# A change to a kernel

A Trainium2 kernel in raw Bass. Each change is traced through the code before it is run; then its result is given, and at the end why.

## The inputs

From the reference program:

~~~python
D_MODEL = 1024
BATCH = 1
SEQ = 256
DEPTH = 2
HEAD_DIM = 64
ROPE_THETA = 10000.0
RMS_EPS = 1e-6
ATTN_HEADS = 8
ATTN_WIDTH = ATTN_HEADS * HEAD_DIM
MOBA_BLOCK = 256
MOBA_TOPK = 3
MOBA_QUERY_CHUNK = 16
NEG_INF = -1e30
CONV_WIDTH = 512
CONV_GROUPS = 8
CONV_KERNEL = 3
RET_HEADS = 4
RET_QK_WIDTH = RET_HEADS * HEAD_DIM
RET_V_DIM = 2 * HEAD_DIM
RET_V_WIDTH = RET_HEADS * RET_V_DIM
RET_CHUNK = 128
N_BRANCHES = 3
IN_PROJ_WIDTH = 3 * ATTN_WIDTH + 3 * CONV_WIDTH + 2 * RET_QK_WIDTH + 2 * RET_V_WIDTH + N_BRANCHES * D_MODEL
D_FF = 3584
N_EXPERTS = 8
TOP_K = 2
D_FF_EXPERT = 3584
N_DENSE = (DEPTH + 1) // 2
N_MOE = DEPTH // 2
kernel_name = "hybrid_moba_shortconv_retention_moe_block"
_drawn_inputs = setup_inputs
def setup_inputs(seed: int = 0) -> dict:
    key = jax.random.key(seed)
    ks = jax.random.split(key, 20)
    f32 = jnp.float32
    def nrm(k, shape, scale):
        return jax.random.normal(k, shape, f32) * scale
    def gain(k, shape):
        return 1.0 + 0.02 * jax.random.normal(k, shape, f32)
    return {
        "x": nrm(ks[0], (BATCH, SEQ, D_MODEL), 1.0),
        "mix_norm_w": gain(ks[1], (DEPTH, D_MODEL)),
        "w_in": nrm(ks[2], (DEPTH, D_MODEL, IN_PROJ_WIDTH), D_MODEL ** -0.5),
        "conv_w": nrm(ks[3], (DEPTH, CONV_KERNEL, CONV_WIDTH), CONV_KERNEL ** -0.5),
        "conv_b": nrm(ks[4], (DEPTH, CONV_WIDTH), 0.01),
        "ret_norm_w": gain(ks[5], (DEPTH, RET_V_WIDTH)),
        "w_br_attn": nrm(ks[6], (DEPTH, ATTN_WIDTH, D_MODEL), ATTN_WIDTH ** -0.5),
        "w_br_conv": nrm(ks[7], (DEPTH, CONV_WIDTH, D_MODEL), CONV_WIDTH ** -0.5),
        "w_br_ret": nrm(ks[8], (DEPTH, RET_V_WIDTH, D_MODEL), RET_V_WIDTH ** -0.5),
        "w_out": nrm(ks[9], (DEPTH, D_MODEL, D_MODEL), D_MODEL ** -0.5),
        "ffn_norm_w": gain(ks[10], (DEPTH, D_MODEL)),
        "dense_w_gate": nrm(ks[11], (N_DENSE, D_MODEL, D_FF), D_MODEL ** -0.5),
        "dense_w_up": nrm(ks[12], (N_DENSE, D_MODEL, D_FF), D_MODEL ** -0.5),
        "dense_w_down": nrm(ks[13], (N_DENSE, D_FF, D_MODEL), D_FF ** -0.5),
        "moe_router": nrm(ks[14], (N_MOE, D_MODEL, N_EXPERTS), D_MODEL ** -0.5),
        "moe_w_gate": nrm(ks[15], (N_MOE, N_EXPERTS, D_MODEL, D_FF_EXPERT), D_MODEL ** -0.5),
        "moe_w_up": nrm(ks[16], (N_MOE, N_EXPERTS, D_MODEL, D_FF_EXPERT), D_MODEL ** -0.5),
        "moe_w_down": nrm(ks[17], (N_MOE, N_EXPERTS, D_FF_EXPERT, D_MODEL), D_FF_EXPERT ** -0.5),
        "final_norm_w": gain(ks[18], (D_MODEL,)),
    }
def setup_inputs(seed=0):
    import zlib
    import numpy as np
    out = dict(_drawn_inputs(seed))
    spreads = {}
    factors = {}
    for name, (base, spread) in spreads.items():
        noise = np.random.default_rng([zlib.crc32(name.encode()), seed]).standard_normal(out[name].shape)
        drawn = base * np.exp(spread * noise) if base else spread * noise
        out[name] = __import__('jax').numpy.asarray(drawn.astype(out[name].dtype))
    for name, factor in factors.items():
        out[name] = (out[name] * factor).astype(out[name].dtype)
    return out
~~~

## The kernel

This version passes the check below. Parts that the changes do not touch are left out, as marked.

~~~python
from contextlib import ExitStack
import numpy as np
import concourse.bass as bass
from concourse import mybir
F32 = mybir.dt.float32
F32R = mybir.dt.float32r
BF16 = mybir.dt.bfloat16
I32 = mybir.dt.int32
U32 = mybir.dt.uint32
ALU = mybir.AluOpType
ACT = mybir.ActivationFunctionType
AX_X = mybir.AxisListType.X
P = 128
DEPTH = 2
SEQ = 256
D = 1024
KT = D // P
HEAD = 64
EPS = 1e-6
ATTN_HEADS = 8
RET_HEADS = 4
BR_W = 512
BT = BR_W // P
FF = 3584
FCH = FF // 512
NEXP = 8
# ... lines 27 to 32 stand in the diff
BR_ATTN, BR_CONV, BR_RET, OUT_PROJ = 22, 28, 32, 36
CONST_PARTS = (("ident", 128), ("cos", 128), ("sin", 128), ("decay", 512), ("xi", 256), ("zeta", 4),
               ("iota", 128), ("before", 128), ("ones", 128))
CONST_AT = {}
CONST_W = 0
for _name, _w in CONST_PARTS:
    CONST_AT[_name] = (CONST_W, CONST_W + _w)
    CONST_W += _w
def shape_constants():
    c = np.zeros((P, CONST_W), np.float32)
    def put(name, a):
        lo, hi = CONST_AT[name]
        c[:a.shape[0], lo:hi] = a
    inv_freq = (1.0 / (np.float32(10000.0) ** (np.arange(0, HEAD, 2, dtype=np.float32) / HEAD))).astype(np.float32)
    ang = np.arange(SEQ, dtype=np.float32)[:, None] * inv_freq[None, :]
    cos, sin = np.cos(ang), np.sin(ang)
    tokens = lambda a: a.reshape(2, P, HEAD).transpose(1, 0, 2).reshape(P, 2 * HEAD)
    put("cos", tokens(np.concatenate([cos, cos], 1)))
# ... lines 51 to 57 left out
    xi = np.exp((n + 1)[None, :] * log_g[:, None])
    put("xi", np.repeat(xi.reshape(2, 2, P), HEAD, axis=1).reshape(2, P, P).transpose(1, 0, 2).reshape(P, 2 * P))
# ... lines 60 to 69 left out
    def __init__(self, sem, per_layer=0):
        self.sem, self.per_layer = sem, per_layer
    def wait(self, eng, k, layer=0):
# ... lines 73 to 75 left out
        self.sem, self.eng, self.n = sem, eng, 0
# ... lines 77 to 80 left out
def hybrid_trunk_kernel(nc, x, mix_norm_w, w_in, conv_w, conv_b, ret_norm_w, w_br_attn, w_br_conv,
# ... lines 82 to 85 left out
    with ctx:
        at = [(nc.sbuf_base + 31) // 32 * 32]
        def place(name, shape, dt):
            size = int(np.prod(shape[1:])) * (2 if dt == BF16 else 4)
            t = nc.alloc_sbuf_tensor_at(name, shape, dt, offset=at[0])
            at[0] += (size + 31) // 32 * 32
            return t
        raw = place("raw", [P, RAW, UNIT], F32)
# ... lines 94 to 105 stand in the diff
        router = place("router", [P, KT, NEXP], F32)
        rt = place("rt", [P, KT, 2 * NEXP], F32R)
        region = at[0]
        xT_hi = place("xT_hi", [P, KT, SEQ], F32R)
        xT_lo = place("xT_lo", [P, KT, SEQ], F32R)
        after_xT = at[0]
        ret_qk = place("ret_qk", [P, 2, 512], F32)
        gates_at = at[0]
        qT = place("qT", [P, BT, SEQ], F32)
        kT = place("kT", [P, BT, SEQ], F32)
        v_at = at[0]
        v_attn = place("v_attn", [P, 2, BR_W], F32)
# ... lines 118 to 122 left out
        yC_lo = place("yC_lo", [P, BT, SEQ], F32R)
        uT = place("uT", [P, BT, SEQ + 2], F32)
        rqT = place("rqT", [P, 2, SEQ], F32)
        rkT = place("rkT", [P, 2, SEQ], F32)
        rqxT = place("rqxT", [P, 2, P], F32)
        kzeta = place("kzeta", [P, 4 * HEAD], F32)
        state = place("state", [P, 2 * P], F32)
# ... lines 130 to 135 stand in the diff
        decayed = probsT[:].rearrange("p a b -> p (a b)")[:, 0:1024]
        squares = probs[:].rearrange("p a b -> p (a b)")[:, 0:1024]
        conv = wide[:, 0, :].rearrange("p (c t) -> p c t", c=BT)
        conv_c = wide[:, 1, :].rearrange("p (c t) -> p c t", c=BT)
        at[0] = after_xT
        dn_act = place("dn_act", [P, 2, 512], F32)
        dn_sil = place("dn_sil", [P, 2, 512], F32)
        dnT_hi = place("dnT_hi", [P, 4, SEQ], F32R)
        dnT_lo = place("dnT_lo", [P, 4, SEQ], F32R)
# ... lines 145 to 160 stand in the diff
        top_f = place("top_f", [P, 2, NEXP], F32)
        first = place("first", [P, 2, NEXP], F32)
        second = place("second", [P, 2, NEXP], F32)
        chosen = place("chosen", [P, 2, NEXP], F32)
        share = place("share", [P, 2, NEXP], F32)
        slot_of = place("slot_of", [P, 2, NEXP], F32)
# ... lines 167 to 173 stand in the diff
            return cst[0:rows, lo:hi]
        ident = const("ident")
        def sem(name):
            return ctx.enter_context(nc.semaphore(name))
        def signal(name, per_layer=0):
            return Signal(sem(name), per_layer)
        x_in = [sem("x_in0"), sem("x_in1")]
        norm_w_in = sem("norm_w_in")
# ... lines 182 to 187 stand in the diff
        spare_set = sem("spare_set")
        zeros_set = sem("zeros_set")
        pads_set = sem("pads_set")
        masks_cast = sem("masks_cast")
        chan_ps = sem("chan_ps")
        chan_set = sem("chan_set")
# ... lines 194 to 244 left out
        hidden_ready = sem("hidden_ready")
# ... lines 246 to 248 left out
        ex_silu = sem("ex_silu")
        exT_ps = sem("exT_ps")
        exT_hi_ready = sem("exT_hi_ready")
# ... lines 252 to 274 left out
        res_final = sem("res_final")
        out_ready = sem("out_ready")
        out_stored = sem("out_stored")
        MIX0 = (0, MIX_UNITS + FFN_UNITS)
        DENSE0 = MIX_UNITS
        MOE0 = 2 * MIX_UNITS + FFN_UNITS
# ... lines 281 to 296 stand in the diff
        def _(sp):
            for t in range(2):
# ... lines 299 to 309 stand in the diff
                return w[bass.ds(row, 2 * P), :].rearrange("(k p) n -> p k n", p=P)
            def load_mixer(layer):
                n = MIX0[layer]
                for c, chunk in enumerate(CHUNKS):
                    if layer == 0 and c == 1:
                        sp.dma_start(chan_rows[0:8, :], ret_norm_w.rearrange("l (c p) -> (l c) p", p=P)).then_inc(params_in, 16)
                        sp.dma_start(chan_rows[8:32, :], conv_w.rearrange("l j (c p) -> (l j c) p", p=P))\
                                .then_inc(params_in, 16)
                        sp.dma_start(chan_rows[32:40, :], conv_b.rearrange("l (c p) -> (l c) p", p=P)).then_inc(params_in, 16)
                        sp.dma_start(probs[:, 0, :], masks).then_inc(params_in, 16)
                        sp.dma_start(router[:], moe_router[0].rearrange("(k p) e -> p k e", p=P)).then_inc(params_in, 16)
                    for half in range(2):
                        load(n, wide_unit(w_in[layer], half * 512, chunk * 512))
                        n += 1
                    if c in (10, 12, 13):
                        w = {10: w_br_attn, 12: w_br_conv, 13: w_br_ret}[c]
                        for h in range(2):
                            load(n, deep_unit(w[layer], h * 2 * P))
                            n += 1
                for h in range(4):
                    load(n, deep_unit(w_out[layer], h * 2 * P))
                    n += 1
            load_mixer(0)
            gate, up, down = dense_w_gate[0], dense_w_up[0], dense_w_down[0]
            for h in range(2):
                load(DENSE0 + h, wide_unit(gate, h * 512, 0))
            with sp.Fori(0, 6) as i:
                for h in range(2):
                    load(DENSE0 + 2 + h, wide_unit(up, h * 512, i * 512), i)
                for h in range(2):
                    load(DENSE0 + 4 + h, wide_unit(gate, h * 512, i * 512 + 512), i)
                for h in range(2):
                    load(DENSE0 + 6 + h, deep_unit(down, i * 512 + h * 2 * P), i)
            for h in range(2):
                load(DENSE0 + 38 + h, wide_unit(up, h * 512, (FCH - 1) * 512))
            for h in range(2):
                load(DENSE0 + 40 + h, deep_unit(down, (FCH - 1) * 512 + h * 2 * P))
            load_mixer(1)
            gate = moe_w_gate[0].rearrange("e k f -> (e k) f")
# ... lines 349 to 369 stand in the diff
            with sp.If(flag > 0):
                load_experts(CROWD0)
            for t in range(2):
                sp.wait_ge(out_ready, t + 1)
                sp.dma_start(out[0, t * P:(t + 1) * P, :], wide[:, t, :]).then_inc(out_stored, 16)
            sp.wait_ge(out_stored, 32)
        @block.gpsimd
        def _(pool):
# ... lines 378 to 381 left out
        def _(pe):
# ... lines 383 to 388 left out
            def wide_unit(j, x_hi, x_lo, kt0, banks, r=0):
                wait_split(pe, j, r)
                s = j % SPLIT
                for k in range(4):
                    cols = slice(k * 512, k * 512 + 512)
                    for t, bank in enumerate(banks):
                        tok = slice(t * P, t * P + P)
                        last = three(ps[:, bank, :], x_hi[:, kt0 + k, tok], x_lo[:, kt0 + k, tok],
                                     w_hi[:, s, cols], w_lo[:, s, cols],
                                     start=(kt0 == 0 and k == 0), stop=(kt0 == 4 and k == 3))
                last.then_inc(unit_used, 1)
            def deep_unit(j, x_hi, x_lo, kt0, banks, start, stop, r=0):
                wait_split(pe, j, r)
                s = j % SPLIT
                for k in range(2):
                    for t, pair in enumerate(banks):
                        tok = slice(t * P, t * P + P)
                        for half, bank in enumerate(pair):
                            cols = slice(k * 1024 + half * 512, k * 1024 + half * 512 + 512)
                            last = three(ps[:, bank, :], x_hi[:, kt0 + k, tok],
                                         x_lo[:, kt0 + k, tok], w_hi[:, s, cols], w_lo[:, s, cols],
                                         start=(start and k == 0), stop=(stop and k == 1))
                last.then_inc(unit_used, 1)
            def channel_unit(j, kt0, bank0):
                wait_split(pe, j, 0)
                s = j % SPLIT
                for k in range(4):
                    for cb in range(4):
                        cols = slice(k * 512 + cb * P, k * 512 + cb * P + P)
                        o = ps[:, bank0 + cb // 2, (cb % 2) * SEQ:(cb % 2) * SEQ + SEQ]
                        last = three(o, w_hi[:, s, cols], w_lo[:, s, cols], xT_hi[:, kt0 + k, :],
                                     xT_lo[:, kt0 + k, :], start=(kt0 == 0 and k == 0 and cb % 2 == 0),
                                     stop=(kt0 == 4 and k == 3))
                last.then_inc(unit_used, 1)
            SUMS, EX_SUMS = ((4, 5), (6, 7)), ((2, 3),)
            BRANCH = ((4, 6), (5, 7))
            def transpose(o, i):
                return nc.tensor.transpose(o, i, ident[0:i.shape[0], 0:i.shape[0]])
# ... lines 427 to 429 left out
            def deep_pair(j, x_hi, x_lo, kt0, banks, r=0):
                wait_split(pe, j + 1, r)
                for t, pair in enumerate(banks):
                    tok = slice(t * P, t * P + P)
                    for u in range(2):
                        s = (j + u) % SPLIT
                        for k in range(2):
                            for half, bank in enumerate(pair):
                                cols = slice(k * 1024 + half * 512, k * 1024 + half * 512 + 512)
                                last = three(ps[:, bank, :], x_hi[:, kt0 + 2 * u + k, tok],
                                             x_lo[:, kt0 + 2 * u + k, tok], w_hi[:, s, cols], w_lo[:, s, cols],
                                             start=False, stop=(u == 1 and k == 1))
                        if t == 1:
                            last.then_inc(unit_used, 1)
# ... lines 444 to 451 left out
            def first_pair(q, j, banks):
                def half_products(u, t):
                    s, tok = (j + u) % SPLIT, slice(t * P, t * P + P)
                    for k in range(4):
                        cols = slice(k * 512, k * 512 + 512)
                        last = three(ps[:, banks[t], :], xT_hi[:, 4 * u + k, tok], xT_lo[:, 4 * u + k, tok],
                                     w_hi[:, s, cols], w_lo[:, s, cols], start=(u == 0 and k == 0),
# ... lines 459 to 473 left out
                half_products(0, 1).then_inc(unit_used, 1)
                half_products(1, 1).then_inc(unit_used, 1)
            def mixer(L):
                base = MIX0[L]
                def attention_scores(g):
                    for odd in range(2):
                        for j in (odd, odd + 2):
                            hp, r = (4 * g + j) // 2, HEAD * odd
                            o = ps[:, 5 + j // 2, odd * SEQ:odd * SEQ + SEQ]
# ... lines 483 to 487 left out
                        if odd == 0:
# ... lines 489 to 511 left out
                def chunk(c, n):
                    for half in range(2):
                        wide_unit(n + half, xT_hi, xT_lo, 4 * half, [2 * (c % 2), 2 * (c % 2) + 1])
# ... lines 515 to 517 left out
                if L == 0:
                    pe.wait_ge(params_in, 16 * 5)
                    transpose(ps[:, 4, 0:40], chan_rows[:, :]).then_inc(chan_ps, 1)
                chunk(2, n + 4)
                rope_done.wait(pe, 2, L)
                for c in range(4):
                    for t in range(2):
                        col = (c % 2) * SEQ + t * P
                        transpose(ps[:, 4 + c // 2, col:col + P], wide[:, t, c * P:c * P + P])
                        last = transpose(ps[:, 6 + c // 2, col:col + P], wide[:, t, 512 + c * P:512 + c * P + P])
# ... lines 528 to 550 left out
                for c in range(2):
                    for t in range(2):
                        col = c * SEQ + t * P
                        transpose(ps[:, 5, col:col + P], ret_qk[:, t, c * P:c * P + P])
                        last = transpose(ps[:, 6, col:col + P], ret_qk[:, t, SEQ + c * P:SEQ + c * P + P])
# ... lines 556 to 560 left out
                for odd in range(2):
                    for h in (odd, odd + 2):
# ... lines 563 to 594 left out
                for c in range(BT):
                    for t in range(2):
                        col = (c % 2) * SEQ + t * P
# ... lines 598 to 634 left out
            def dense():
                first_pair(1, DENSE0, [0, 1])
                open_sums(range(4, 8))
                def turn(i):
                    pe.wait_ge(hidden_ready, i)
                    for k in range(4):
                        for t in range(2):
                            last = transpose(ps[:, 2 + t, k * P:k * P + P], dn_act[:, t, k * P:k * P + P])
                    last.then_inc(dnT_ps, 1)
# ... lines 644 to 657 left out
                pe.wait_ge(dnT_hi_ready, FCH)
                pe.wait_ge(dnT_lo_ready, FCH)
# ... lines 660 to 688 left out
            def experts(base, done):
                gather(done + 1)
                for h in range(2):
                    pe.wait_ge(ex_lo_ready, 2 * done + h + 1)
                    wide_unit(base + h, ex_hi, ex_lo, 4 * h, [0])
                def expert(e, last_one):
# ... lines 695 to 698 left out
                    pe.wait_ge(res_added, e * 2 + (2 * done + 6))
# ... lines 700 to 706 left out
                    def turn(n):
                        pe.wait_ge(hidden_ready, n + FCH)
                        for k in range(4):
                            last = transpose(ps[:, 4, k * P:k * P + P], ex_act[:, k * P:k * P + P])
                        last.then_inc(exT_ps, 1)
                    with pe.Fori(0, 6) as i:
                        v = r + i
                        pe.wait_ge(ex_silu, f + i + 1)
# ... lines 715 to 720 left out
                        for h in range(2):
                            deep_unit(base + 8 + h, exT_hi, exT_lo, 2 * h, EX_SUMS, False, False, v)
                    turn(f + FCH)
                    if not last_one:
                        gather(e + (done + 2))
                    pe.wait_ge(exT_lo_ready, f + FCH)
                    for h in range(2):
                        deep_unit(base + 40 + h, exT_hi, exT_lo, 2 * h, EX_SUMS, False, h == 1, r)
                    if not last_one:
                        pe.wait_ge(ex_lo_ready, e * 2 + (2 * done + 4))
                        for h in range(2):
                            wide_unit(base + FFN_UNITS + h, ex_hi, ex_lo, 4 * h, [0], r)
                    pe.wait_ge(ey_lo_ready, e + (done + 1))
                    pe.wait_ge(put_back_ready, e + (done + 1))
                    for t in range(2):
                        for half in range(2):
                            o, cols = ps[:, 4 + 2 * t + half, :], slice(half * 512, half * 512 + 512)
                            mm(o, put_back[:, t * P:t * P + P], ey_hi[:, cols], start=True, stop=False)
                            last = mm(o, put_back[:, t * P:t * P + P], ey_lo[:, cols], start=False, stop=True)
                        last.then_inc(back_ps, 1)
                with pe.Fori(0, NEXP - 1) as e:
                    expert(e, False)
                expert(NEXP - 1, True)
# ... lines 744 to 750 left out
            experts(MOE0, 0)
            pe.wait_ge(routed, 1)
            flag = pe.value_load(crowded[0:1, 0:1], min_val=0, max_val=1)
            with pe.If(flag > 0):
                experts(CROWD0, NEXP)
        @block.scalar
        def _(act):
# ... lines 758 to 766 left out
            def root(t):
                chain(run(wide[:, t, :], res[:, t, :], ACT.Square, accum_out=stat[:, t:t + 1]))
                run(stat[:, 2 + t:3 + t], stat[:, t:t + 1], ACT.Sqrt, scale=1.0 / D, bias=EPS)\
# ... lines 770 to 772 left out
            def turn_normed(q, t):
                act.wait_ge(normed_ps, 2 * q + t + 1)
                for half in range(2):
                    run(xT_hi[:, 4 * half:4 * half + 4, t * P:t * P + P],
                        ps[:, 2 + 2 * t + half, :].rearrange("p (k t) -> p k t", k=4), ACT.Copy)\
                        .then_inc(xT_hi_ready, 1)
            def cross(q, n):
                split_hi(act, n)
# ... lines 781 to 783 left out
                split_hi(act, n + 1)
# ... lines 785 to 791 left out
                if q < 3:
                    split_hi(act, n + 2)
            def mixer(L):
                base = MIX0[L]
# ... lines 796 to 805 left out
                def turn_probs(g):
                    probsT_ps.wait(act, g + 1, L)
                    run(probsT[:, :, 0:SEQ], ps[:, 5:7, :].rearrange("p b (j q) -> p (b j) q", j=2), ACT.Copy)\
                        .then_inc(probsT_ready0.sem, 1)
                def turn_attention(g):
                    attn_ps.wait(act, g + 1, L)
                    run(yA_hi[:, 2 * g:2 * g + 2, :], ps[:, 4, :].rearrange("p (c t) -> p c t", c=2), ACT.Copy)\
# ... lines 813 to 816 left out
                def turn_merged(half, bank0):
                    for t in range(2):
                        mergedT_ps.wait(act, 2 * half + t + 1, L)
                        run(xT_hi[:, 4 * half:4 * half + 4, t * P:t * P + P],
                            ps[:, bank0 + t, :].rearrange("p (k t) -> p k t", k=4), ACT.Copy).then_inc(mT_hi.sem, 1)
                for m in range(3, MIX_UNITS):
                    act.wait_ge(unit_used, base + m - 2)
                    if m == 6:
                        load_norm_w(2 * L + 1)
                    if m == 4 and L == 0:
                        act.wait_ge(params_in, 16 * 5)
                        run(msk[:], probs[:, 0, :], ACT.Copy).then_inc(masks_cast, 1)
                    if m == 8:
                        run(v_attn[:], ps[:, 0:2, :], ACT.Copy).then_inc(v_copied.sem, 1)
                        qkT_ps.wait(act, 1, L)
                        run(qT[:].rearrange("p c t -> p (c t)"), ps[:, 4:6, :].rearrange("p b n -> p (b n)"),
                            ACT.Copy).then_inc(qT_ready.sem, 1)
                    if m == 10:
                        exps(0)
                    if m == 12:
                        run(v_ret[:], ps[:, 0:2, :], ACT.Copy).then_inc(v_copied.sem, 1)
                    if m == 13:
                        turn_probs(0)
                    if m == 14:
                        run(conv_c.rearrange("p c t -> p (c t)"), ps[:, 2:4, :].rearrange("p b n -> p (b n)"),
                            ACT.Copy).then_inc(conv_c_copied.sem, 1)
# ... lines 843 to 846 left out
                    if m == 18:
                        turn_attention(1)
                        ret_qkT_ps.wait(act, 1, L)
                        run(rqT[:].rearrange("p c t -> p (c t)"), ps[:, 5, :], ACT.Copy).then_inc(rqT_ready.sem, 1)
                        conv_y_ready.wait(act, 1, L)
                        run(yC_hi[:], conv, ACT.Copy).then_inc(conv_hi.sem, 1)
# ... lines 853 to 865 left out
                    if m == 26:
                        ret_yT_ps.wait(act, 1, L)
                        for c in range(BT):
                            last = run(yA_hi[:, c, :], ps[:, c // 2, (c % 2) * SEQ:(c % 2) * SEQ + SEQ], ACT.Copy,
# ... lines 870 to 887 left out
                    split_hi(act, base + m)
            def dense():
                def silu(n):
                    run(dn_sil[:], ps[:, 0:2, :], ACT.Silu).then_inc(dn_silu, 1)
                def turn(i):
                    act.wait_ge(dnT_ps, i)
                    run(dnT_hi[:].rearrange("p k (t n) -> p t k n", t=2),
                        ps[:, 2:4, :].rearrange("p t (k n) -> p t k n", k=4), ACT.Copy).then_inc(dnT_hi_ready, 1)
                split_hi(act, DENSE0 + 3)
                act.wait_ge(unit_used, DENSE0 + 2)
                silu(0)
                split_hi(act, DENSE0 + 4)
                load_norm_w(2)
                with act.Fori(0, 6) as i:
                    split_hi(act, DENSE0 + 5, i)
                    split_hi(act, DENSE0 + 6, i)
                    turn(i + 1)
                    split_hi(act, DENSE0 + 7, i)
                    act.wait_ge(unit_used, i * RAW + (DENSE0 + 6))
                    silu(i + 1)
                    for j in (8, 9, 10):
                        split_hi(act, DENSE0 + j, i)
                split_hi(act, DENSE0 + 41)
                turn(FCH)
            def experts(base, done):
                def take_gathered(n):
                    for half in range(2):
# ... lines 915 to 972 stand in the diff
                act.wait_ge(x_in[t], 16)
                root(t)
            turn_normed(0, 0)
            split_hi(act, 0)
            turn_normed(0, 1)
            split_hi(act, 1)
            split_hi(act, 2)
# ... lines 980 to 982 left out
            cross(2, MIX0[1])
            mixer(1)
            run(rt[:, :, 0:NEXP], router[:], ACT.Copy).then_inc(router_hi, 1)
            cross(3, MOE0)
            for t in range(2):
                act.wait_ge(normed, 7 + t)
                run(tok_hi[:, t, :], wide[:, t, :], ACT.Copy).then_inc(tok_hi_ready, 1)
            act.wait_ge(gap_ready, 1)
            run(prob[:, 2:4], prob[:, 0:2], ACT.Exp).then_inc(gap_exp, 1)
            split_hi(act, MOE0 + 2)
            load_norm_w(4)
            experts(MOE0, 0)
            act.wait_ge(routed, 1)
            flag = act.value_load(crowded[0:1, 0:1], min_val=0, max_val=1)
            with act.If(flag > 0):
                experts(CROWD0, NEXP)
# ... lines 999 to 1002 left out
        def _(dve):
# ... lines 1004 to 1011 left out
            def normalise_tile(q, t):
                dve.wait_ge(root_ready, 2 * q + t + 1)
                rsqrt(stat[:, 4 + t:5 + t], stat[:, 2 + t:3 + t], stat[:, t:t + 1], 1.0 / D, stat[:, 6 + t:7 + t])
# ... lines 1015 to 1024 left out
            def cross(q, n, sums):
# ... lines 1026 to 1028 left out
                split_lo(dve, n)
# ... lines 1030 to 1032 left out
                dve.wait_ge(unit_used, n)
                add_residual(1)
                if q < 3:
                    turn_normed(q, 0)
                    split_lo(dve, n + 1)
                    normalise_tile(q, 1)
                    turn_normed(q, 1)
                    split_lo(dve, n + 2)
# ... lines 1041 to 1044 left out
            def mixer(L):
                base = MIX0[L]
                def rope(k, dst, bank):
                    if k or L:
                        rope_done.wait(dve, k, L)
                    for t in range(2):
                        heads = ps[:, bank + t, :].rearrange("p (h d) -> p h d", h=8)
                        cos = const("cos")[:, t * HEAD:t * HEAD + HEAD]
                        sin = const("sin")[:, t * HEAD:t * HEAD + HEAD]
                        o = dst(t).rearrange("p (h d) -> p h d", h=8)
                        tmp = rope_tmp.rearrange("p (h d) -> p h d", h=8)
                        half = HEAD // 2
                        v.tensor_tensor(o, heads, cos.unsqueeze(1).to_broadcast([P, 8, HEAD]), ALU.mult)
# ... lines 1058 to 1061 left out
                        last = v.tensor_tensor(dst(t), dst(t), rope_tmp, ALU.add)
# ... lines 1063 to 1106 left out
                for m in range(3, MIX_UNITS):
                    dve.wait_ge(unit_used, base + m - 2)
# ... lines 1109 to 1150 left out
                    if m == 18:
# ... lines 1152 to 1161 left out
                        v.tensor_tensor(rqxT[:], rqT[:, :, P:SEQ], const("xi").rearrange("p (c t) -> p c t", c=2),
# ... lines 1163 to 1205 left out
                    split_lo(dve, base + m)
            def dense():
                def activate(i):
                    dve.wait_ge(dn_silu, i)
                    v.tensor_tensor(dn_act[:], dn_sil[:], ps[:, 2:4, :], ALU.mult).then_inc(hidden_ready, 1)
                def turn(i):
                    dve.wait_ge(dnT_hi_ready, i)
                    for t in range(2):
                        tok = slice(t * P, t * P + P)
                        last = v.tensor_tensor(dnT_lo[:, :, tok],
                                               ps[:, 2 + t, :].rearrange("p (k n) -> p k n", k=4),
                                               dnT_hi[:, :, tok].bitcast(F32), ALU.subtract)
                    last.then_inc(dnT_lo_ready, 1)
                split_lo(dve, DENSE0 + 3)
                split_lo(dve, DENSE0 + 4)
                with dve.Fori(0, 6) as i:
                    split_lo(dve, DENSE0 + 5, i)
                    dve.wait_ge(unit_used, i * RAW + (DENSE0 + 4))
                    activate(i + 1)
                    split_lo(dve, DENSE0 + 6, i)
                    turn(i + 1)
                    for j in (7, 8, 9, 10):
                        split_lo(dve, DENSE0 + j, i)
                split_lo(dve, DENSE0 + 41)
                dve.wait_ge(unit_used, DENSE0 + 40)
                activate(FCH)
                turn(FCH)
            def one_hot(e):
                for t in range(2):
                    last = v.tensor_scalar(put_in[:, t, :], const("iota"), slot_of[:, t, bass.ds(e, 1)], None,
                                           ALU.is_equal)
                last.then_inc(put_in_ready, 1)
            def route():
# ... lines 1239 to 1243 left out
                parts = ps[:, 0, 0:4 * NEXP].rearrange("p (t h e) -> p t h e", t=2, h=2)
# ... lines 1245 to 1250 left out
                eight = const("iota")[:, 0:NEXP]
# ... lines 1252 to 1273 left out
                split_lo(dve, MOE0 + 1)
            def experts(base, done):
                def take_gathered(n):
                    for half in range(2):
                        dve.wait_ge(ex_hi_ready, n + half + 1)
                        v.tensor_tensor(ex_lo[:, 4 * half:4 * half + 4, :],
# ... lines 1280 to 1330 stand in the diff
                                        ps[:, 4 + 2 * t:6 + 2 * t, :].rearrange("p b n -> p (b n)"), ALU.add)\
                            .then_inc(res_added, 1)
                if done:
                    one_hot(0)
                    for j in range(3):
                        split_lo(dve, base + j)
                take_gathered(2 * done)
# ... lines 1338 to 1346 stand in the diff
            turn_normed(0, 0)
            split_lo(dve, 0)
            turn_normed(0, 1)
            split_lo(dve, 1)
            split_lo(dve, 2)
            dve.wait_ge(consts_in, 16)
# ... lines 1353 to 1358 left out
            cross(2, MIX0[1], down_sums)
            mixer(1)
            dve.wait_ge(router_hi, 1)
            v.tensor_tensor(rt[:, :, NEXP:2 * NEXP], router[:], rt[:, :, 0:NEXP].bitcast(F32), ALU.subtract)\
                .then_inc(router_lo, 1)
            cross(3, MOE0, out_proj_sums)
# ... lines 1365 to 1367 left out
            experts(MOE0, 0)
# ... lines 1369 to 1372 left out
            with dve.If(flag > 0):
                dve.wait_ge(res_added, 6 + 2 * NEXP)
                v.tensor_scalar(slot_of[:], slot_of[:], -float(P), None, ALU.add).then_inc(slots_moved, 1)
                dve.wait_ge(slots_moved, 1)
                experts(CROWD0, NEXP)
                finish(4 * NEXP)
            with dve.Else():
                finish(2 * NEXP)
# ... lines 1381 to 1385 left out
def kernel(**inputs):
# ... lines 1387 to 1393 left out
    for name, a in [(n, inputs[n]) for n in _INS] + [("consts", consts), ("masks", masks)]:
        a = _np.ascontiguousarray(a)
        arrays[f"in_{name}_dram"] = a
        args.append(nc.dram_tensor(f"in_{name}_dram", a.shape, _mybir.dt.from_np(a.dtype), kind="ExternalInput").ap())
    args.append(nc.dram_tensor("out_0_dram", (1, SEQ, D), F32, kind="ExternalOutput").ap())
# ... lines 1399 to 1401 left out
~~~

## The check

Each version is built for the chip and then run in the instruction-level simulator with its race detector on. The run must end, and the outputs must be finite and agree with the reference within bounds. A version can fail by a data race, a semaphore race, a deadlock, NaN or inf, wrong values, a read of memory that it has not written, or a refusal by the build. The simulator fills memory that was never written with NaN and refuses most reads of bytes that still belong to an earlier tile.

## Change 1, to the kernel above

~~~diff
--- before.py
+++ after.py
@@ -27,6 +27,7 @@
 UNIT = 2048
 RAW = 6
 SPLIT = 3
+DEEP = 2 * RAW
 MIX_UNITS = 40
 FFN_UNITS = 6 * FCH
 CHUNKS = (0, 1, 2, 6, 7, 4, 5, 3, 8, 9, 10, 11, 12, 13, 14)
@@ -94,12 +95,13 @@
         w_hi = place("w_hi", [P, SPLIT, UNIT], F32R)
         w_lo = place("w_lo", [P, SPLIT, UNIT], F32R)
         res = place("res", [P, 2, D], F32)
+        wide_at = at[0]
         wide = place("wide", [P, 2, D], F32)
+        cst_at = at[0]
         cst = place("cst", [P, CONST_W], F32)
         msk = place("msk", [P, 3 * P], BF16)
         zeros = place("zeros", [P, 512], BF16)
         norm_w = place("norm_w", [P, D], F32)
-        chan_rows = place("chan_rows", [40, P], F32)
         chan = place("chan", [P, 40], F32)
         stat = place("stat", [P, 64], F32)
         spare = place("spare", [P, 9], F32)
@@ -130,6 +132,7 @@
         v_ret = place("v_ret", [P, 2, BR_W], F32)
         ret_gate = place("ret_gate", [P, 2, BR_W], F32)
         assert at[0] <= nc.sbuf_usable_end, at[0]
+        chan_rows = nc.alloc_sbuf_tensor_at("chan_rows", [40, P], F32, offset=at[0] - BR_W * 8)
         gates = nc.alloc_sbuf_tensor_at("gates", [P, 2, D], F32, offset=gates_at)
         ret_o = nc.alloc_sbuf_tensor_at("ret_o", [P, 2, BR_W], F32, offset=v_at)
         rope_tmp = probsT[:].rearrange("p a b -> p (a b)")[:, 0:512]
@@ -145,16 +148,23 @@
         at[0] = after_xT
         tok_hi = place("tok_hi", [P, 2, D], F32R)
         tok_lo = place("tok_lo", [P, 2, D], F32R)
+        deep = place("deep", [P, RAW, UNIT], F32)
+        assert at[0] <= nc.sbuf_usable_end, at[0]
+        at[0] = region
         ex_hi = place("ex_hi", [P, KT, P], F32R)
         ex_lo = place("ex_lo", [P, KT, P], F32R)
-        put_in = place("put_in", [P, 2, P], F32R)
-        put_back = place("put_back", [P, SEQ], F32R)
         ex_act = place("ex_act", [P, 512], F32)
         ex_sil = place("ex_sil", [P, 512], F32)
         exT_hi = place("exT_hi", [P, 4, P], F32R)
         exT_lo = place("exT_lo", [P, 4, P], F32R)
+        assert at[0] <= after_xT, at[0]
+        at[0] = wide_at
         ey_hi = place("ey_hi", [P, D], F32R)
         ey_lo = place("ey_lo", [P, D], F32R)
+        assert at[0] <= cst_at, at[0]
+        at[0] = cst_at + CONST_AT["cos"][0] * 4
+        put_in = place("put_in", [P, 2, P], F32R)
+        put_back = place("put_back", [P, SEQ], F32R)
         logits = place("logits", [P, 2, NEXP], F32)
         top = place("top", [P, 2, NEXP], F32)
         top_at = place("top_at", [P, 2, NEXP], U32)
@@ -167,7 +177,7 @@
         prob = place("prob", [P, 8], F32)
         slot_w = place("slot_w", [P, 1], F32)
         crowded = place("crowded", [P, 1], I32)
-        assert at[0] <= nc.sbuf_usable_end, at[0]
+        assert at[0] <= cst_at + CONST_AT["xi"][1] * 4, at[0]
         ps = ctx.enter_context(nc.psum_tensor("ps", [P, 8, 512], F32))
         def const(name, rows=P):
             lo, hi = CONST_AT[name]
@@ -182,6 +192,7 @@
         consts_in = sem("consts_in")
         params_in = sem("params_in")
         landed = [sem(f"landed{i}") for i in range(RAW)]
+        deep_landed = [sem(f"deep_landed{i}") for i in range(RAW)]
         hi_ready = sem("hi_ready")
         lo_ready = sem("lo_ready")
         unit_used = sem("unit_used")
@@ -281,16 +292,26 @@
         CROWD0 = MOE0 + NEXP * FFN_UNITS
         def wait_split(eng, j, r):
             eng.wait_ge(lo_ready, r * RAW + (j + 1))
+        def turn_of(j):
+            return RAW if j < MOE0 else DEEP
+        def source(j):
+            turns, k = divmod(j - MOE0, DEEP)
+            if j < MOE0:
+                return raw[:, j % RAW, :], landed[j % RAW], j // RAW + 1
+            if k < RAW:
+                return deep[:, k, :], deep_landed[k], turns + 1
+            return raw[:, j % RAW, :], landed[j % RAW], (MOE0 + k - DEEP) // RAW + 2 + turns
         def split_hi(act, j, r=0):
-            act.wait_ge(landed[j % RAW], r * 16 + (j // RAW + 1) * 16)
+            unit, arrived, count = source(j)
+            act.wait_ge(arrived, r * 16 + count * 16)
             if j >= SPLIT:
-                act.wait_ge(unit_used, r * RAW + (j - SPLIT + 1))
-            nc.scalar.activation(w_hi[:, j % SPLIT, :], raw[:, j % RAW, :], ACT.Copy).then_inc(hi_ready, 1)
+                act.wait_ge(unit_used, r * turn_of(j) + (j - SPLIT + 1))
+            nc.scalar.activation(w_hi[:, j % SPLIT, :], unit, ACT.Copy).then_inc(hi_ready, 1)
         def split_lo(dve, j, r=0):
-            dve.wait_ge(hi_ready, r * RAW + (j + 1))
+            dve.wait_ge(hi_ready, r * turn_of(j) + (j + 1))
             if j >= SPLIT:
-                dve.wait_ge(unit_used, r * RAW + (j - SPLIT + 1))
-            nc.vector.tensor_tensor(w_lo[:, j % SPLIT, :], raw[:, j % RAW, :],
+                dve.wait_ge(unit_used, r * turn_of(j) + (j - SPLIT + 1))
+            nc.vector.tensor_tensor(w_lo[:, j % SPLIT, :], source(j)[0],
                                     w_hi[:, j % SPLIT, :].bitcast(F32), ALU.subtract).then_inc(lo_ready, 1)
         block = ctx.enter_context(nc.Block())
         @block.sync
@@ -299,11 +320,10 @@
                 sp.dma_start(res[:, t, :], x[0, t * P:(t + 1) * P, :]).then_inc(x_in[t], 16)
             sp.dma_start(cst[:], consts).then_inc(consts_in, 16)
             def load(j, src, r=0):
+                unit, arrived, _ = source(j)
                 if j >= RAW:
-                    sp.wait_ge(lo_ready, r * RAW + (j - RAW + 1))
-                shape = src.shape
-                dst = raw[:, j % RAW, :].rearrange("p (k n) -> p k n", n=shape[-1])
-                sp.dma_start(dst, src).then_inc(landed[j % RAW], 16)
+                    sp.wait_ge(lo_ready, r * turn_of(j) + (j - turn_of(j) + 1))
+                sp.dma_start(unit.rearrange("p (k n) -> p k n", n=src.shape[-1]), src).then_inc(arrived, 16)
             def wide_unit(w, k_half, col):
                 return w[bass.ds(k_half, 512), bass.ds(col, 512)].rearrange("(k p) n -> p k n", p=P)
             def deep_unit(w, row):
@@ -349,21 +369,26 @@
             up = moe_w_up[0].rearrange("e k f -> (e k) f")
             down = moe_w_down[0].rearrange("e f d -> (e f) d")
             def load_experts(base):
-                with sp.Fori(0, NEXP) as e:
-                    for h in range(2):
-                        load(base + h, wide_unit(gate, e * D + h * 512, 0), e * FCH)
-                    for h in range(2):
-                        load(base + 2 + h, wide_unit(up, e * D + h * 512, 0), e * FCH)
-                    with sp.Fori(0, 6) as i:
-                        r = e * FCH + i
+                with sp.Fori(0, NEXP // 2) as pair:
+                    r = pair * FCH
+                    for odd in range(2):
+                        e, n = pair * 2 + odd, base + odd * FFN_UNITS
                         for h in range(2):
-                            load(base + 4 + h, wide_unit(gate, e * D + h * 512, i * 512 + 512), r)
+                            load(n + h, wide_unit(gate, e * D + h * 512, 0), r)
                         for h in range(2):
-                            load(base + 6 + h, wide_unit(up, e * D + h * 512, i * 512 + 512), r)
+                            load(n + 2 + h, wide_unit(up, e * D + h * 512, 0), r)
+                        with sp.Fori(0, (FCH - 1) // 2) as i:
+                            for s in range(2):
+                                m, col = n + RAW * s + 4, i * 1024 + s * 512
+                                for h in range(2):
+                                    load(m + h, wide_unit(gate, e * D + h * 512, col + 512), r + i)
+                                for h in range(2):
+                                    load(m + 2 + h, wide_unit(up, e * D + h * 512, col + 512), r + i)
+                                for h in range(2):
+                                    load(m + 4 + h, deep_unit(down, e * FF + (col + h * 2 * P)), r + i)
                         for h in range(2):
-                            load(base + 8 + h, deep_unit(down, e * FF + i * 512 + h * 2 * P), r)
-                    for h in range(2):
-                        load(base + 40 + h, deep_unit(down, e * FF + ((FCH - 1) * 512 + h * 2 * P)), e * FCH)
+                            load(n + 40 + h, deep_unit(down, e * FF + ((FCH - 1) * 512 + h * 2 * P)), r)
+            sp.wait_ge(unit_used, MIX0[1] + BR_RET + 2)
             load_experts(MOE0)
             sp.wait_ge(routed, 1)
             flag = sp.value_load(crowded[0:1, 0:1], min_val=0, max_val=1)
@@ -915,58 +940,63 @@
                         act.wait_ge(gathered_ps, n + half)
                         run(ex_hi[:, 4 * half:4 * half + 4, :],
                             ps[:, 5 + half, :].rearrange("p (k t) -> p k t", k=4), ACT.Copy).then_inc(ex_hi_ready, 1)
-                def expert(e, last_one):
-                    r = e * FCH
-                    f = r + done * FCH
-                    def silu(n, unit):
+                def expert(pair, odd, last_one=False):
+                    e, r, n = pair * 2 + odd, pair * FCH, base + odd * FFN_UNITS
+                    f = pair * (2 * FCH) + (odd + done) * FCH
+                    def silu(c, unit):
                         act.wait_ge(unit_used, unit)
-                        act.wait_ge(hidden_ready, n + FCH)
+                        act.wait_ge(hidden_ready, c + FCH)
                         run(ex_sil[:], ps[:, 0, :], ACT.Silu).then_inc(ex_silu, 1)
-                    def turn(n):
-                        act.wait_ge(exT_ps, n)
+                    def turn(c):
+                        act.wait_ge(exT_ps, c)
                         run(exT_hi[:], ps[:, 4, :].rearrange("p (k t) -> p k t", k=4), ACT.Copy)\
                             .then_inc(exT_hi_ready, 1)
-                    silu(f, r * RAW + (base + 2))
+                    silu(f, r * DEEP + (n + 2))
                     for j in (4, 5):
-                        split_hi(act, base + j, r)
+                        split_hi(act, n + j, r)
                     act.wait_ge(put_back_ps, e + (done + 1))
                     run(put_back[:], ps[:, 7, 0:SEQ], ACT.Copy).then_inc(put_back_ready, 1)
-                    def step(i, splits=(8, 9, 10, 11)):
-                        v = r + i
-                        split_hi(act, base + 6, v)
-                        split_hi(act, base + 7, v)
-                        turn(f + i + 1)
-                        silu(f + i + 1, v * RAW + (base + 6))
+                    def step(i, s, splits=(8, 9, 10, 11)):
+                        w, m, c = r + i, n + RAW * s, f + i * 2 + s
+                        split_hi(act, m + 6, w)
+                        split_hi(act, m + 7, w)
+                        turn(c + 1)
+                        silu(c + 1, w * DEEP + (m + 6))
                         for j in splits:
-                            split_hi(act, base + j, v)
-                    with act.Fori(0, FCH - 1 - last_one) as i:
-                        step(i)
+                            split_hi(act, m + j, w)
+                    double_steps = (FCH - 1) // 2
+                    with act.Fori(0, double_steps - last_one) as i:
+                        step(i, 0)
+                        step(i, 1)
                     if last_one:
-                        step(FCH - 2, (8, 9, 10))
+                        step(double_steps - 1, 0)
+                        step(double_steps - 1, 1, (8, 9, 10))
                     turn(f + FCH)
                     if last_one:
-                        split_hi(act, base + 41, r)
+                        split_hi(act, n + 41, r)
                     if not last_one:
-                        split_hi(act, base + 42, r)
+                        split_hi(act, n + 42, r)
                         take_gathered(e * 2 + (2 * done + 3))
-                        split_hi(act, base + 43, r)
+                        split_hi(act, n + 43, r)
                     else:
                         ready_root(4 + done // NEXP)
-                    act.wait_ge(unit_used, r * RAW + (base + FFN_UNITS))
+                    act.wait_ge(unit_used, r * DEEP + (n + FFN_UNITS))
                     act.wait_ge(slot_w_ready, e + (done + 1))
                     run(ey_hi[:], ps[:, 2:4, :].rearrange("p b n -> p (b n)"), ACT.Copy, scale=slot_w[:, 0:1])\
                         .then_inc(ey_hi_ready, 1)
                     if not last_one:
-                        split_hi(act, base + 44, r)
-                        split_hi(act, base + 45, r)
+                        split_hi(act, n + 44, r)
+                        split_hi(act, n + 45, r)
                 if done:
                     for j in range(3):
                         split_hi(act, base + j)
                 take_gathered(2 * done + 1)
                 split_hi(act, base + 3)
-                with act.Fori(0, NEXP - 1) as e:
-                    expert(e, False)
-                expert(NEXP - 1, True)
+                with act.Fori(0, NEXP // 2 - 1) as pair:
+                    expert(pair, 0)
+                    expert(pair, 1)
+                expert(NEXP // 2 - 1, 0)
+                expert(NEXP // 2 - 1, 1, last_one=True)
             act.wait_ge(spare_set, 1)
             ready_root(0)
             for t in range(2):
@@ -1280,51 +1310,54 @@
                                         ps[:, 5 + half, :].rearrange("p (k t) -> p k t", k=4),
                                         ex_hi[:, 4 * half:4 * half + 4, :].bitcast(F32), ALU.subtract)\
                             .then_inc(ex_lo_ready, 1)
-                def expert(e, last_one):
-                    r = e * FCH
-                    f = r + done * FCH
-                    def activate(n, unit):
+                def expert(pair, odd, last_one=False):
+                    e, r, n = pair * 2 + odd, pair * FCH, base + odd * FFN_UNITS
+                    f = pair * (2 * FCH) + (odd + done) * FCH
+                    def activate(c, unit):
                         dve.wait_ge(unit_used, unit)
-                        dve.wait_ge(ex_silu, n)
+                        dve.wait_ge(ex_silu, c)
                         v.tensor_tensor(ex_act[:], ex_sil[:], ps[:, 1, :], ALU.mult).then_inc(hidden_ready, 1)
-                    def turn(n):
-                        dve.wait_ge(exT_hi_ready, n)
+                    def turn(c):
+                        dve.wait_ge(exT_hi_ready, c)
                         v.tensor_tensor(exT_lo[:], ps[:, 4, :].rearrange("p (k t) -> p k t", k=4),
                                         exT_hi[:].bitcast(F32), ALU.subtract).then_inc(exT_lo_ready, 1)
-                    split_lo(dve, base + 4, r)
-                    split_lo(dve, base + 5, r)
-                    activate(f + 1, r * RAW + (base + 4))
+                    split_lo(dve, n + 4, r)
+                    split_lo(dve, n + 5, r)
+                    activate(f + 1, r * DEEP + (n + 4))
                     dve.wait_ge(put_back_ready, e + (done + 1))
                     v.tensor_copy(slot_w[:], ps[:, 7, SEQ:SEQ + 1]).then_inc(slot_w_ready, 1)
                     if not last_one:
                         one_hot(e + 1)
-                    def step(i, splits=(10, 11)):
-                        w = r + i
-                        split_lo(dve, base + 6, w)
-                        split_lo(dve, base + 7, w)
-                        turn(f + i + 1)
-                        split_lo(dve, base + 8, w)
-                        split_lo(dve, base + 9, w)
-                        activate(f + i + 2, w * RAW + (base + 8))
+                    def step(i, s, splits=(10, 11)):
+                        w, m, c = r + i, n + RAW * s, f + i * 2 + s
+                        split_lo(dve, m + 6, w)
+                        split_lo(dve, m + 7, w)
+                        turn(c + 1)
+                        split_lo(dve, m + 8, w)
+                        split_lo(dve, m + 9, w)
+                        activate(c + 2, w * DEEP + (m + 8))
                         for j in splits:
-                            split_lo(dve, base + j, w)
-                    with dve.Fori(0, FCH - 1 - last_one) as i:
-                        step(i)
+                            split_lo(dve, m + j, w)
+                    double_steps = (FCH - 1) // 2
+                    with dve.Fori(0, double_steps - last_one) as i:
+                        step(i, 0)
+                        step(i, 1)
                     if last_one:
-                        step(FCH - 2, (10,))
+                        step(double_steps - 1, 0)
+                        step(double_steps - 1, 1, (10,))
                     turn(f + FCH)
                     if last_one:
-                        split_lo(dve, base + 41, r)
+                        split_lo(dve, n + 41, r)
                     if not last_one:
-                        split_lo(dve, base + 42, r)
+                        split_lo(dve, n + 42, r)
                         take_gathered(e * 2 + (2 * done + 2))
-                        split_lo(dve, base + 43, r)
+                        split_lo(dve, n + 43, r)
                     dve.wait_ge(ey_hi_ready, e + (done + 1))
                     v.scalar_tensor_tensor(ey_lo[:], ps[:, 2:4, :].rearrange("p b n -> p (b n)"), slot_w[:, 0:1],
                                            ey_hi[:].bitcast(F32), ALU.mult, ALU.subtract).then_inc(ey_lo_ready, 1)
                     if not last_one:
-                        split_lo(dve, base + 44, r)
-                        split_lo(dve, base + 45, r)
+                        split_lo(dve, n + 44, r)
+                        split_lo(dve, n + 45, r)
                     for t in range(2):
                         dve.wait_ge(back_ps, e * 2 + (2 * done + t + 1))
                         v.tensor_tensor(res[:, t, :], res[:, t, :],
@@ -1338,9 +1371,11 @@
                 if not done:
                     split_lo(dve, base + 2)
                 split_lo(dve, base + 3)
-                with dve.Fori(0, NEXP - 1) as e:
-                    expert(e, False)
-                expert(NEXP - 1, True)
+                with dve.Fori(0, NEXP // 2 - 1) as pair:
+                    expert(pair, 0)
+                    expert(pair, 1)
+                expert(NEXP // 2 - 1, 0)
+                expert(NEXP // 2 - 1, 1, last_one=True)
             for t in range(2):
                 dve.wait_ge(x_in[t], 16)
                 normalise_tile(0, t)
~~~

### Trace

**Step 1. Hunks in order.**
- `DEEP = 2 * RAW` = 12 is added.
- `wide_at` and `cst_at` are recorded, and `chan_rows` leaves the persistent area.
- `chan_rows` moves onto the last 4096 bytes of the mixer area, where `ret_gate` lies.
- `deep` [P, 6, 2048] follows `tok_lo`. The `ex_*` tiles move onto `xT_hi`/`xT_lo`, `ey_hi`/`ey_lo` onto `wide`, and `put_in`, `put_back` and the routing tiles onto `cos`..`xi` in `cst`. The end assert changes.
- Six semaphores `deep_landed` are added.
- `turn_of` and `source` are new; `split_hi`, `split_lo` and `load` use them.
- `load_experts` becomes four pairs with double inner steps, preceded by a wait on `unit_used`.
- The scalar and vector `experts` become pairs. The PE code is unchanged.

**Step 2. Space.** From the base: raw 49152, w_hi and w_lo 49152, res 8192, wide 8192, cst 1540 floats = 6160, padded to 6176. Then msk 768, zeros 1024, norm_w 4096, chan 160, stat 256, spare 64, router 256, rt 512. `region` is base + 128000.
- xT_hi and xT_lo add 16384, giving `after_xT` = 144384. The tok tiles add 16384 and `deep` 49152, so the end is 209920 plus the base.
- Usable space is about 208 KiB, which leaves about 2,900 bytes. The value of `nc.sbuf_base` is not printed; by size this fits.
- The mixer area only loses the 512 bytes of `chan_rows`.

**Step 3. Smaller asserts.**
- ex tiles: 4096 + 4096 + 4 × 2048 = 16384, exactly `after_xT - region`.
- ey tiles: 8192, exactly `wide`.
- cst window: from float 128 to float 1152, 4096 bytes. put_in and put_back take 2048, nine [P, 2, 8] tiles 576, and prob, slot_w and crowded 96. The sum 2720 fits, and `iota`, `before` and `ones` stay outside it.

**Step 4. `source` counts.** MIX0[1] = 82, MOE0 = 122.
- j = 122: k = 0, deep slot 0, count 1.
- j = 128: k = 6, raw slot 2. Earlier users are 2, 8, ..., 116, twenty loads, so this is number 21. The formula gives 116 // 6 + 2 = 21.
- j = 133: raw slot 1, earlier users 1..121, twenty-one loads; 121 // 6 + 2 = 22.
- j = 134: turns = 1, deep slot 0, count 2.

One `r` is 12 units: each raw and deep slot is visited once, so `r * 16` is right. A pair is 84 units = 7 × 12, hence `r = pair * FCH`. CROWD0 is 336 = 28 × 12 above MOE0, so its phase is unchanged. 12 is a multiple of SPLIT.

**Step 5. Slot reuse in `load`.** For j = 122 the wait is lo_ready ≥ 111; for j = 128 it is 117, which says unit 116, the previous owner of raw slot 2, was split. j = 133 waits for 122, covering unit 121. Deep slots are reused at distance 12 under the same wait. `split_lo` waits for `hi_ready`, so its increment also covers the scalar read. Each in-flight slot has its own landing semaphore, and a slot is reloaded only after both splits read it. Hence two DMAs never fill one count together.

**Step 6. Can the early deep loads hit live mixer data?** `deep` starts at after_xT + 16384. Before it lie `ret_qk`, `qT`, `kT`, `v_attn`, and with them `gates` (4096..12288) and `ret_o` (12288..16384). Under it lie probs, probsT, the yA/yC tiles, `uT` through `ret_gate`.
- The load waits for `unit_used` ≥ 82 + 32 + 2 = 116: mixer units up to 33, the second unit of BR_RET. In `deep_unit` that increment hangs on the last product.
- The Trainium skill's TensorE page has matmuls start and end in program order, so all PE reads of yA and yC are then over. The vector and scalar work that makes yA from `ret_gate`, `v_ret` and `state` is upstream in data.
- Units 34..39 need xT, gates, wide and PSUM, as far as printed. The merge lines on both engines are left out; scratch in `probs` there could not be seen. No printed line reads the deep range after unit 33.

**Step 7. Could that wait hang SP?** All 40 units of `load_mixer(1)` are issued before it, and units 114 and 115 need nothing of the expert loads. It opens.

**Step 8. `chan_rows` on `ret_gate`.** It is loaded in layer 0 at c = 1 and transposed by PE after `params_in` 80, before `chunk(2)`. The gate's projection is a later chunk, and its evacuation depends on PE work after that transpose. The exact write is not printed, but its data cannot exist earlier. Layer 1 never reads `chan_rows`.

**Step 9. ex tiles on xT.** ex_hi is written after `gathered_ps`. PE issues the router products from xT before the gather, and in-order completion ends those reads. PE had waited for xT_lo, so the vector read of xT_hi was earlier too. ex_lo follows `ex_hi_ready`. ex_sil waits for `unit_used`, ex_act for ex_silu, and exT follows exT_ps. No printed expert product reads xT.

**Step 10. ey tiles on wide.** `tok_hi` copies wide on the scalar engine, and tok_lo, computed from it after `tok_hi_ready`, must precede the gather that uses it, hence expert unit 1. The ey_hi write waits for all 42 units. At the end, is wide rewritten while PE still reads ey? The vector engine adds both tiles, the second after `back_ps` for t = 1, before it enters `finish`, so the last product reading ey is complete. `ready_root`, issued before the last ey_hi, has its body unseen, but its call before any x load cannot depend on wide.

**Step 11. Routing tiles on cst.** cos, sin, decay and xi belong to rope and retention in the mixers. Routing comes after `cross(3, ...)`, downstream of layer 1. put_back is written by scalar after `put_back_ps`. The crowded second pass needs `iota` and `slot_of`, both kept.

**Step 12. Expert loops.** First trip, pair 0, odd 0, i 0, s 0: m = n, c = 0; `turn(1)`, `silu(1, base + 6)`, units 6..11. s = 1: m + 6 = n + 12, `turn(2)`. Middle, pair 1, odd 1, i 1, s 1: f = 14 + 7 = 21, c = 24; unit m + 6 = n + 12 with w = 8 is global 96 + 54 = 150 past base. The old form had e = 3, v = 21 + 3 = 24, 144 + 6 = 150. The two agree.
- Last, pair 3, odd 1: Fori covers i = 0, 1; i = 2 has s = 0 with 8..11 and s = 1 with 8, 9, 10. The final one is n + 16 + 24 = n + 40, followed by 41. None is missed or doubled.
- Other experts run three double steps, to n + 41, then 42..45. For n = base + 42, unit n + 45 gives turns 7, slot 3, count 8: the next pair's fourth load.
- PE waits `lo_ready` at e × 42 + j + 1, equal to the pair form. With done = 8, f adds 56 as before.

**Step 13. Loader order.** For s = 1, col = i × 1024 + 512 and m = n + 10; gate 10, 11, up 12, 13, down 14, 15. At i = 2 the gate column reaches 2560 + 512 = 3072, chunk 6, and the down rows chunk 5. Chunk 6 down is at n + 40. Order and contents match PE. The operands remain an fp32 SBUF source and F32R outputs, as legal as `raw` was.

**Step 14. Weighing.** No printed line gives a fault. The riskiest new access is the DMA into `deep` during layer 1, closed by `sp.wait_ge(unit_used, MIX0[1] + BR_RET + 2)` as far as printed. What remains are the unseen merge scratch and the margin of about 2,900 bytes. The forecast is a pass.

Verdict before the run: it passes the check (chance of passing: 82 in 100).

### Result

The version passed the check.

## Why change 1 passed

A near version failed with a data race:

~~~text
PsumBankConflict: PSUM bank conflict (core 0): DVE READ(ps) and the earlier PE WRITE(ps) both use PSUM bank 1, partitions 0-31, and nothing orders them: the earlier instruction is PE instruction #4902 and engine DVE is only synchronized with PE instructions through #4890.
Prior Instruction I-4291 :  PE Matmult out=[dt.float32@ps_set+512:[[4096, 128], [1, 512]]] in=[dt.float32r@w_hi_50_set+5632:[[6144, 128], [1, 512]], dt.float32r@ex_lo_94_set+896:[[1024, 128], [1, 128]]] start_tensor_calc=False stop_tensor_calc=True tile_size=(128, 128) tile_position=(0, 0)  update:S[unit_used]++1
[cut]
~~~

From that version to this one:

~~~diff
--- before.py
+++ after.py
@@ -1324,5 +1324,5 @@
                     split_lo(dve, n + 4, r)
                     split_lo(dve, n + 5, r)
-                    activate(f + 1, r * RAW + (n + 4))
+                    activate(f + 1, r * DEEP + (n + 4))
                     dve.wait_ge(put_back_ready, e + (done + 1))
                     v.tensor_copy(slot_w[:], ps[:, 7, SEQ:SEQ + 1]).then_inc(slot_w_ready, 1)
~~~

The place that could most easily break is the unit count in the waits. `r` is now `pair * FCH`, so each step of `r` stands for `DEEP` = 12 units, and every scalar or vector wait on a unit count (`unit_used`, `hi_ready`) that multiplies this `r` must scale by it. `activate(f + 1, r * DEEP + (n + 4))` holds the vector engine until the up projection (units n + 2 and n + 3, bank 1) is complete.

The near version had `r * RAW`. In pair 0, `r` is 0 and both forms agree. In pair 1, even expert, it asks for 122 + 4 + 42 = 168 instead of 122 + 4 + 84 = 210, already met. The `ex_silu` wait covers only the gate units, and `split_lo(dve, n + 5, r)` only unit n + 2.

The message fits: bank 1, `ex_lo` offset 896 = k-tile 7, `w_hi` offset 5632 = slot 2 and k = 3. That is the last product of unit n + 3 (209 % 3 = 2), `stop_tensor_calc=True`, with `unit_used` incremented. DVE is synchronised through #4890, twelve instructions before #4902, likely one wide unit (4 k-tiles × 3 products). The pair and expert are likely, since the message does not name them.

The deciding rule, stated by the message and the Trainium skill's PSUM page, is that two engines may not use one bank and quadrant unordered. In the old kernel `r` was `e * FCH`, for which `RAW` was right.

The trace in hindsight. The forecast was right. Steps 4, 5 and 12 carried it: they recount `source`, slot reuse and the pair arithmetic. The unit mapping in step 12 (12 × 8 + 54 = 150) gives the right scale, but no step evaluates the `unit_used` threshold of `activate`, the line where the near version broke. 

Left-out lines carry the merge scratch in step 6, the `ret_gate` evacuation in step 8, the gather in steps 9 and 11, `ready_root` and `finish` in step 10, and PE's `r` in step 12. The result settles the space margin of step 2 and, for the simulator and the paths that ran, these overlays; it proves nothing about a chip, which was not run.

To carry over. When a loop is regrouped so that its counter covers more units, recount every semaphore threshold that multiplies it, on each consumer engine, at the first trip where the counter is not zero; at zero an old and a new factor agree.
